# A change to a kernel

A Trainium2 kernel in raw Bass. Each change is traced through the code before it is run; then its result is given, and at the end why.

## The inputs

From the reference program:

~~~python
D_MODEL = 1024
BATCH = 1
SEQ = 1024
DEPTH = 1
DEC_BATCH = 1
DEC_SEQ = 32
PAST_LEN = 128
CHUNK = 64
Q_BLOCK = 128
RMS_EPS = 1e-6
NEG_INF = -1e30
MLA_HEADS = 8
QK_NOPE = 64
QK_ROPE = 32
QK_DIM = QK_NOPE + QK_ROPE
V_DIM = 64
Q_LORA = 256
KV_LORA = 128
ROPE_BASE = 10000.0
ATTN_SCALE = QK_DIM ** -0.5
RWKV_HEADS = 8
RWKV_HEAD = 64
RWKV_DIM = RWKV_HEADS * RWKV_HEAD
W_LORA = 64
A_LORA = 64
G_LORA = 128
LN_X_EPS = 64e-5
N_BRANCH = 2
BRANCH_DIM = 512
MLA_COLS = Q_LORA + KV_LORA + QK_ROPE
RWKV_COLS = 3 * RWKV_DIM + W_LORA + A_LORA + G_LORA
GATE_COLS = N_BRANCH * D_MODEL
IN_COLS = MLA_COLS + RWKV_COLS + GATE_COLS
N_GROUPS = 4
EXPERTS_PER_GROUP = 8
N_EXPERTS = N_GROUPS * EXPERTS_PER_GROUP
EXPERT_FF = 256
TOP_K = 2
MOE_BLOCK = 128
kernel_name = "hybrid_mla_rwkv7_hiermoe_stream_step"
~~~

The reference program's inputs, by name, type and shape:

~~~text
x_prompt: float32 [1, 1024, 1024]
x_sample: float32 [1, 32, 1024]
cache_kv_latent: float32 [1, 1, 128, 128]
cache_k_rope: float32 [1, 1, 128, 32]
state_wkv: float32 [1, 1, 8, 64, 64]
state_shift: float32 [1, 1, 1, 1792]
norm_mix_g: float32 [1, 1024]
w_in: float32 [1, 1024, 4256]
q_norm_g: float32 [1, 256]
w_uq: float32 [1, 256, 8, 96]
kv_norm_g: float32 [1, 128]
w_ukv: float32 [1, 128, 8, 128]
q_head_norm_g: float32 [1, 96]
k_head_norm_g: float32 [1, 96]
rwkv_mu: float32 [1, 1792]
rwkv_w0: float32 [1, 512]
rwkv_w2: float32 [1, 64, 512]
rwkv_a0: float32 [1, 512]
rwkv_a2: float32 [1, 64, 512]
rwkv_g2: float32 [1, 128, 512]
rwkv_k_k: float32 [1, 512]
rwkv_k_a: float32 [1, 512]
rwkv_r_k: float32 [1, 8, 64]
rwkv_lnx_g: float32 [1, 512]
rwkv_lnx_b: float32 [1, 512]
w_out: float32 [1, 2, 512, 1024]
norm_ffn_g: float32 [1, 1024]
w_router_group: float32 [1, 1024, 4]
b_router_group: float32 [1, 4]
w_router_expert: float32 [1, 1024, 4, 8]
b_router_expert: float32 [1, 4, 8]
w_expert_gate: float32 [1, 32, 1024, 256]
w_expert_up: float32 [1, 32, 1024, 256]
w_expert_down: float32 [1, 32, 256, 1024]
~~~

## The kernel

This version passes the check below. Parts that the changes do not touch are left out, as marked.

~~~python
import math
from contextlib import ExitStack
import concourse.bass as bass
from concourse import mybir
F32 = mybir.dt.float32
I32 = mybir.dt.int32
U32 = mybir.dt.uint32
ALU = mybir.AluOpType
ACT = mybir.ActivationFunctionType
AX = mybir.AxisListType.X
P = 128
D = 1024
DC = D // P
SEQ, DEC, PAST = 1024, 32, 128
NPT = SEQ // P
NT = NPT + 1
PAST_TILE = NT
EPS = 1e-6
H, NOPE, ROPE, VD = 8, 64, 32, 64
# ... lines 20 to 24 left out
HB = H // 2
# ... lines 26 to 29 left out
PAIRS = RD // P
# ... lines 31 to 33 left out
NG, EPG, NE, FF = 4, 8, 32, 256
RT = NG + NE
# ... lines 36 to 39 left out
START = 1
class InOrder:
    def __init__(self, eng, sem):
        self.eng, self.sem, self.n = eng, sem, 0
# ... lines 44 to 50 left out
def at(x, t):
    s = x[bass.ds(t, 1)]
    names = "bcdef"[:len(s.shape) - 2]
    return s.rearrange("o a " + " ".join(names) + " -> (o a) " + " ".join(names))
def goes_on(eng, sem):
    eng.sem_inc(sem, 1)
def prime(nc, sems):
    with nc.Block() as block:
        @block.sync
        def _(sp):
            for s in sems:
                sp.sem_inc(s, START)
# ... lines 63 to 68 left out
def spread(ap, shape):
    return ap.broadcast_to(shape)
def inputs_stage(nc, io):
    HK = H * QK // 2
    with ExitStack() as c:
        sb = lambda n, s: c.enter_context(nc.sbuf_tensor("a_" + n, s, F32))
        sems = []
        def sem(n):
            sems.append(c.enter_context(nc.semaphore("a_" + n)))
            return sems[-1]
        banks = [c.enter_context(nc.psum_tensor(f"a_ps{i}", [P, 512], F32)) for i in range(8)]
# ... lines 80 to 84 left out
        ident = sb("ident", [P, P])
# ... lines 86 to 95 left out
        junk = sb("junk", [P, D])
# ... lines 97 to 103 left out
        ms = sb("ms", [P, 2])
# ... lines 105 to 122 left out
        x_in, xT_in, h_stored = ([sem(f"{n}{j}") for j in range(2)] for n in ("x_in", "xT_in", "h_stored"))
# ... lines 124 to 135 left out
            def load_x(t):
                if t >= 2:
                    sp.wait_ge(x_squared, t - 1)
                sp.dma_start(x[t % 2][:], io["x"][t]).then_inc(x_in[t % 2], 16)
# ... lines 140 to 319 left out
            def square(t):
                act.wait_ge(x_in[t % 2], 16 * (t // 2 + 1))
                act.activation(junk[:], x[t % 2][:], ACT.Square, accum_out=rs[:, t:t + 1]).then_inc(x_squared, 1)
            def root(t):
                act.wait_ge(r_ms, t + 1)
                act.activation(rs[:, t:t + 1], rs[:, t:t + 1], ACT.Sqrt).then_inc(r_root, 1)
# ... lines 326 to 404 left out
            def project(t):
                pe.wait_ge(h_ready, t + 1)
                if t >= 1:
                    pe.wait_ge(p1_copied, t)
                for k in range(DC):
                    mm = pe.matmul(banks[P1_BANK][:, 0:MLA], hT[t % 2][:, k, :], w[:, k, :], start=(k == 0), stop=(k == DC - 1))
                mm.then_inc(p1_done, 1)
# ... lines 412 to 468 left out
def mixing(nc, io):
    LEVELS = (2, 4, 8, 16, 32, 64)
    NL = len(LEVELS)
    TURNED = sum(2 * w <= 32 for w in LEVELS)
    UNITS, UW = 4, 512
    ITEMS = UNITS * NT
    LAST = NT - 1
    levels_of = lambda t: NL if t < LAST else sum(w < DEC for w in LEVELS)
    there = lambda t: 0 <= t < NT
    with ExitStack() as c:
        sb = lambda n, s: c.enter_context(nc.sbuf_tensor("b_" + n, s, F32))
        sems = []
        def sem(n):
            sems.append(c.enter_context(nc.semaphore("b_" + n)))
            return sems[-1]
        banks = [c.enter_context(nc.psum_tensor(f"b_ps{i}", [P, 512], F32)) for i in range(8)]
# ... lines 485 to 488 left out
        ident = sb("ident", [P, P])
# ... lines 490 to 493 left out
        causal = sb("causal", [P, 2 * P])
# ... lines 495 to 498 left out
        logits = [sb(f"logits{j}", [P, UW]) for j in range(2)]
# ... lines 500 to 509 left out
        bias = sb("bias", [P, 2])
# ... lines 511 to 521 left out
        T = sb("T", [P, H, P])
# ... lines 523 to 527 left out
        S = [sb(f"S{j}", [P, PAIRS, P]) for j in range(2)]
# ... lines 529 to 547 left out
        CONSTS = 11
        def after(eng, sem, n):
            if n > 0:
                eng.wait_ge(sem, n)
# ... lines 552 to 570 left out
                sp.dma_start(io["gate_d"][tile_of(q), :, unit_of(q), :], logits[q % 2][:]).then_inc(logits_stored[q % 2], 16)
# ... lines 572 to 618 left out
        def _(dve):
# ... lines 620 to 661 left out
            def products(n, p):
# ... lines 663 to 665 left out
                for j in range(2):
                    ins = dve.tensor_tensor(m[:, 2 * p + j], banks[(C0, C1)[j]][:].rearrange("p (a b) -> p a b", a=2),
# ... lines 668 to 676 left out
            def next_state(t):
# ... lines 678 to 685 left out
                ins = dve.tensor_tensor(S_next[:], grown[:], col(wc[t % 3][:], PAIRS), ALU.mult)
# ... lines 687 to 731 left out
            def merge(t, i):
# ... lines 733 to 737 left out
                if i < NL - 1:
                    ins = dve.tensor_tensor(halves(T)[:, :, :, 0, :], halves(T)[:, :, :, 0, :], flat(MERGE), ALU.add)
                if i >= TURNED:
                    ins = dve.tensor_tensor(halves(u)[:, :, :, 1, :], halves(u)[:, :, :, 1, :], flat(MERGE_U), ALU.add)
# ... lines 742 to 781 left out
        def _(act):
# ... lines 783 to 805 left out
            def gate(n):
# ... lines 807 to 833 left out
            def root(t):
                act.wait_ge(var_ready, t + 1)
                act.activation(st[:, 1], st[:, 1], ACT.Sqrt).then_inc(var_root, 1)
# ... lines 837 to 878 left out
        def _(pe):
# ... lines 880 to 909 left out
            def gate(n):
# ... lines 911 to 963 left out
            def state(t):
                real = P if t < LAST else DEC
# ... lines 966 to 982 left out
            def low(t, i):
# ... lines 984 to 987 left out
                for h in range(H):
                    half = T[:, h, :].rearrange("p (j e i) -> p j e i", e=2, i=LEVELS[i])[:, :, 0, :]
# ... lines 990 to 1039 left out
def attention(nc, io, keep):
    STEPS = NT
    with ExitStack() as c:
        sb = lambda n, s: c.enter_context(nc.sbuf_tensor("c_" + n, s, F32))
        sems = []
        def sem(n):
            sems.append(c.enter_context(nc.semaphore("c_" + n)))
            return sems[-1]
# ... lines 1048 to 1051 left out
        ident = sb("ident", [P, P])
# ... lines 1053 to 1061 left out
        (const_in, score_done, score_free, top_ready, exp_done, turn_done, turn_dve, turn_act, probs_free, pv_done, acc_copied,
         total_free, nothing_set, overflow_filled, dve_step) = (sem(n) for n in (
             "const_in score_done score_free top_ready exp_done turn_done turn_dve turn_act probs_free pv_done acc_copied "
             "total_free nothing_set overflow_filled dve_step").split())
        head_in = [sem("head_in0"), sem("head_in1")]
        out_stored = [sem("out_stored0"), sem("out_stored1")]
        nothing = sb("nothing", [P, D])
        prime(nc, [s for s in sems if not s.name.endswith("_step")])
# ... lines 1070 to 1083 left out
        def _(sp):
# ... lines 1085 to 1090 left out
            def body(u, ahead):
                for j in range(2):
                    part = bass.ds(u * 2 + j, 1)
                    sp.dma_start(keep["wo"][:, part, :], io["w_out"][:, part, :]).then_inc(keep["branch_weights_in"], 16)
                    sp.wait_ge(acc_copied, ROUND * u + STEPS * (j + 1) + START)
                    sp.dma_start(io["oa_d"][:, :, bass.ds(u * 2 + j, 1), :].rearrange("t p o n -> p t (o n)"),
                                 out[j][:]).then_inc(out_stored[j], 16)
                    if ahead:
                        load(u + 1, j)
            sp.dma_start(ident[:], io["ident"]).then_inc(const_in, 16)
# ... lines 1101 to 1103 left out
            with sp.Fori(0, OVERFLOW) as n:
                sp.dma_start(at(io["y_d"], n + NE), nothing[:]).then_inc(overflow_filled, 16)
# ... lines 1106 to 1113 left out
        def _(dve):
# ... lines 1115 to 1122 left out
            def body(u, ahead):
                step.lap()
                for p in range(ROUND):
                    b, s, j = p % 2, tile_of(p), head_of(p)
                    n = min(4, len(keys[s]))
                    G = ROUND * u + p
                    dve.wait_ge(turn_done, 2 * G + 1 + START)
                    dve.wait_ge(pv_done, G + START)
                    if s < NPT:
                        dve.tensor_copy(probsT[:, 0:n, :], turned[0][:, 0:n * P].rearrange("p (a b) -> p a b", b=P)).then_inc(turn_dve, 1)
                    else:
                        step(dve.tensor_copy(probsT[:, 0, :], turned[0][:, 0:P]))
                        dve.tensor_copy(probsT[0:DEC, 1, :], turned[0][0:DEC, P:2 * P]).then_inc(turn_dve, 1)
                    if p + 2 < ROUND + ahead:
                        maximum(u, p + 2)
                    dve.wait_ge(exp_done, G + 1 + START)
                    dve.wait_ge(acc_copied, G + START)
                    step(dve.reciprocal(inv[:], total[:, b:b + 1]))
                    dve.sem_inc(total_free, 1)
                    if s == 0:
                        dve.wait_ge(out_stored[j], 16 * u + START)
                    dve.wait_ge(pv_done, G + 1 + START)
                    dve.tensor_scalar(out[j][:, s, :], acc[:, 0:VD], inv[:, 0:1], None, ALU.mult).then_inc(acc_copied, 1)
            maximum(0, 0)
            maximum(0, 1)
            rounds(dve, body)
        @block.scalar
        def _(act):
# ... lines 1151 to 1153 left out
            def exponential(u, p):
# ... lines 1155 to 1159 left out
                act.activation(probs[b][:, 0:width[s]], score[b][:].rearrange("p a n -> p (a n)")[:, 0:width[s]],
                               ACT.Exp, bias=top[:, b:b + 1], accum_out=total[:, b:b + 1]).then_inc(exp_done, 1)
                act.wait_ge(exp_done, G + 1 + START)
                act.sem_inc(score_free, 1)
            def body(u, ahead):
                for p in range(ROUND):
                    if p + 1 < ROUND + ahead:
                        exponential(u, p + 1)
                    n = len(keys[tile_of(p)])
                    G = ROUND * u + p
                    if n > 4:
                        act.wait_ge(turn_done, 2 * G + 2 + START)
                        act.wait_ge(pv_done, G + START)
                        act.activation(probsT[:, 4:n, :], turned[1][:, 0:(n - 4) * P], ACT.Copy).then_inc(turn_act, 1)
            exponential(0, 0)
            rounds(act, body)
        @block.tensor
        def _(pe):
# ... lines 1178 to 1192 left out
            def body(u, ahead):
                for p in range(ROUND):
# ... lines 1195 to 1201 left out
                    for n, (_, m) in enumerate(keys[s]):
                        mm = pe.transpose(turned[n // 4][0:m, n % 4 * P:(n % 4 + 1) * P], probs[b][:, n * P:n * P + m], ident[:])
# ... lines 1204 to 1208 left out
                    pe.wait_ge(turn_dve, G + 1 + START)
                    if wide:
                        pe.wait_ge(turn_act, wide_before(u, p) + 1 + START)
                    pe.sem_inc(probs_free, 1)
                    pe.wait_ge(acc_copied, G + START)
                    for n, (k, m) in enumerate(keys[s]):
                        mm = pe.matmul(acc[:, 0:VD], probsT[0:m, n, :], v[j][0:m, k, :], start=(n == 0), stop=(n == len(keys[s]) - 1))
                    mm.then_inc(pv_done, 1)
            scores(0, 0)
            scores(0, 1)
            rounds(pe, body)
def merge(nc, io, keep):
    UNITS = 4
    with ExitStack() as c:
        sb = lambda n, s, d=F32: c.enter_context(nc.sbuf_tensor("d_" + n, s, d))
        sems = []
        def sem(n):
            sems.append(c.enter_context(nc.semaphore("d_" + n)))
            return sems[-1]
        banks = [c.enter_context(nc.psum_tensor(f"d_ps{i}", [P, 512], F32)) for i in range(8)]
        wo = keep["wo"]
        wr = sb("wr", [P, DC, RT])
        br = sb("br", [P, RT])
        ident = sb("ident", [P, P])
        before = sb("before", [P, P])
        ones = sb("ones", [P, P])
# ... lines 1235 to 1249 stand in the diff
        gtop = sb("gtop", [P, 8])
# ... lines 1251 to 1323 stand in the diff
            pool.memset(gpad[:], -BIG)
            pool.memset(run[:], 0.0).then_inc(set_done, 1)
# ... lines 1326 to 1502 stand in the diff
def slots(nc, io, keep):
    BLOCKS = NE + OVERFLOW + 2
    NBMAX = -(-(SEQ + DEC) // CAP)
    with ExitStack() as c:
        sb = lambda n, s, d=F32: c.enter_context(nc.sbuf_tensor("e_" + n, s, d))
        sems = []
        def sem(n):
            sems.append(c.enter_context(nc.semaphore("e_" + n)))
            return sems[-1]
        more = sb("more", [P, NE])
        bounds = sb("bounds", [P, NBMAX - 1])
        gt = sb("gt", [P, NE, NBMAX - 1])
        upto = sb("upto", [P, NE])
        one = sb("one", [P, NE])
        base = sb("base", [P, NE])
        count_up = sb("count_up", [P, NE])
        owned = sb("owned", [P, OVERFLOW, NE])
        q = sb("q", [P, NT, 2])
        ge = sb("ge", [P, NT, 2, NBMAX - 1])
        hb = sb("hb", [P, NT, 2, NE])
        bb = sb("bb", [P, NT, 2])
        over = sb("over", [P, NT, 2])
        place = sb("place", [P, NT, 2])
        fixed = sb("fixed", [P, 2, NT, 2])
        zeros = sb("zeros", [P, BLOCKS], I32)
        token = sb("token", [P, NT], I32)
        table = [[sb(f"table{t}_{k}", [P, 1], I32) for k in range(2)] for t in range(NT)]
        tf = sb("tf", [P, NT, 2])
        run, route, row_of, plan = keep["run"], keep["route"], keep["row_of"], keep["plan"]
        planf = sb("planf", [P, OVERFLOW + 1])
        consts_in, set_done, dve_step, ready = (sem(n) for n in ("consts_in", "set_done", "dve_step", "ready"))
        table_set, scattered = keep["gathered"]["table_set"], keep["gathered"]["scattered"]
        prime(nc, [s for s in sems if not s.name.endswith("_step")] + list(keep["weights_in"].values()))
        block = c.enter_context(nc.Block())
        @block.sync
        def _(sp):
            sp.dma_start(count_up[:], io["count_up"].partition_broadcast(P)).then_inc(consts_in, 16)
            sp.dma_start(fixed[:], io["fixed"]).then_inc(consts_in, 16)
            sp.dma_start(token[:], io["token"]).then_inc(consts_in, 16)
# ... lines 1542 to 1545 left out
        def _(pool):
            pool.memset(one[:], 1.0).then_inc(set_done, 1)
            pool.memset(zeros[:], 0).then_inc(set_done, 1)
            pool.wait_ge(set_done, 2 + START)
            pool.dma_start(io["table_d"].rearrange("(p n) o -> p (n o)", p=P), zeros[:]).then_inc(table_set, 16)
            pool.wait_ge(table_set, 16)
            pool.wait_ge(consts_in, 48 + START)
            pool.wait_ge(ready, 1 + START)
            for t in range(NT):
                for k in range(2):
                    pool.indirect_dma_start(io["table_d"], bass.IndirectOffsetOnAxis(ap=table[t][k][:, 0:1], axis=0),
# ... lines 1557 to 1559 left out
        def _(dve):
            step = InOrder(dve, dve_step)
            dve.wait_ge(consts_in, 48 + START)
            dve.wait_ge(set_done, 2 + START)
            step(dve.tensor_scalar(bounds[:], count_up[:, 0:NBMAX - 1], float(CAP), float(CAP), ALU.mult, ALU.add))
            step(dve.tensor_tensor(gt[:], spread(run[:].unsqueeze(2), [P, NE, NBMAX - 1]),
                                   spread(bounds[:].unsqueeze(1), [P, NE, NBMAX - 1]), ALU.is_gt))
            step(dve.tensor_reduce(more[:], gt[:], AX, ALU.add))
            step(dve.tensor_tensor_scan(upto[:], one[:], more[:], 0.0, ALU.mult, ALU.add))
            step(dve.tensor_tensor(base[:], upto[:], more[:], ALU.subtract))
            pos, ex = route[:, :, 2 * NE + 2:2 * NE + 4], route[:, :, 2 * NE:2 * NE + 2]
            for k in range(2):
                step(dve.tensor_tensor(ge[:, :, k, :], spread(pos[:, :, k].unsqueeze(2), [P, NT, NBMAX - 1]),
                                       spread(bounds[:].unsqueeze(1), [P, NT, NBMAX - 1]), ALU.is_ge))
            step(dve.tensor_reduce(q[:], ge[:], AX, ALU.add))
            step(dve.scalar_tensor_tensor(place[:], q[:], -float(CAP), pos, ALU.mult, ALU.add))
            for k in range(2):
                step(dve.tensor_tensor(hb[:, :, k, :], route[:, :, NE * k:NE * k + NE],
                                       spread(base[:].unsqueeze(1), [P, NT, NE]), ALU.mult))
# ... lines 1579 to 1581 left out
            step(dve.tensor_tensor(bb[:], bb[:], ex, ALU.subtract))
# ... lines 1583 to 1587 left out
            for t in range(NT):
                for k in range(2):
                    ins = dve.tensor_copy(table[t][k][:], tf[:, t, k:k + 1])
            ins.then_inc(ready, 1)
            step(dve.scalar_tensor_tensor(bb[:], bb[:], float(CAP), place[:], ALU.mult, ALU.add))
            step(dve.tensor_tensor(bb[:], bb[:], fixed[:, 0], ALU.mult))
            for t in range(NT):
                for k in range(2):
                    ins = dve.tensor_copy(row_of[t][k][:], bb[:, t, k:k + 1])
            step(ins)
            step(dve.tensor_tensor(owned[:], spread(upto[:].unsqueeze(1), [P, OVERFLOW, NE]),
                                   spread(count_up[:, 0:OVERFLOW].unsqueeze(2), [P, OVERFLOW, NE]), ALU.is_le))
# ... lines 1600 to 1603 left out
def experts(nc, io, keep):
    BLOCKS = NE + OVERFLOW + 2
    with ExitStack() as c:
        sb = lambda n, s, d=F32: c.enter_context(nc.sbuf_tensor("f_" + n, s, d))
        sems = []
        def sem(n):
            sems.append(c.enter_context(nc.semaphore("f_" + n)))
            return sems[-1]
        ps = lambda n: c.enter_context(nc.psum_tensor("f_" + n, [P, 512], F32))
        ident = sb("ident", [P, P])
# ... lines 1614 to 1629 left out
        const_in, tokens_in = sem("const_in"), sem("tokens_in")
        s = {n: sem(n) for n in names}
        o = {n: sem("o_" + n) for n in names + ["up_in0", "down_in0"]}
# ... lines 1633 to 1635 left out
        prime(nc, [s for s in sems if not s.name.endswith("_step")])
        block = c.enter_context(nc.Block())
        def gather(pool, s, n, b, free, blk):
            if free is not None:
                pool.wait_ge(s["turn_done"], free + START)
            pool.tensor_copy(index[b][:], tokens[:, bass.ds(blk, 1)]).then_inc(s["index_set"], 1)
            pool.wait_ge(s["index_set"], n + 1 + START)
            goes_on(pool, s["index_seen"])
            pool.indirect_dma_start(xg[b][:], None, io["h2_d"].rearrange("t p n -> (t p) n"),
                                    bass.IndirectOffsetOnAxis(ap=index[b][:, 0:1], axis=0)).then_inc(s["x_in" + str(b)], 16)
        def turn(pe, s, n, b, m):
            pe.wait_ge(s["x_in" + str(b)], 16 * (m + 1))
# ... lines 1648 to 1667 left out
        def project(pe, s, n, wb, m):
            pe.wait_ge(s["midT_copied"], n + 1 + START)
            pe.wait_ge(s["down_in" + str(wb)], 16 * (m + 1) + START)
            pe.wait_ge(s["y_dve"], n + START)
            pe.wait_ge(s["y_act"], n + START)
            for h in range(2):
                for k in range(2):
                    mm = pe.matmul(down[h][:], midT[:, k, :], wd[wb][:, k, 512 * h:512 * h + 512], start=(k == 0), stop=(k == 1))
            mm.then_inc(s["down_done"], 1)
        def copy_turned(eng, copy, s, n, b, free, half, flag):
            eng.wait_ge(s["turn_done"], n + 1 + START)
            if free is not None:
                eng.wait_ge(s["up_done"], free + START)
            copy(xT[b][:, 4 * half:4 * half + 4, :], turned[half][:].rearrange("p (a b) -> p a b", b=P)).then_inc(s[flag], 1)
        def middle(dve, step, s, n, b):
            step.lap()
            dve.wait_ge(s["sig_done"], n + 1 + START)
# ... lines 1685 to 1691 left out
        def copy_y(eng, copy, s, n, b, m, half, flag):
            eng.wait_ge(s["down_done"], n + 1 + START)
            eng.wait_ge(s["y_stored" + str(b)], 16 * m + START)
            copy(y[b][:, 512 * half:512 * half + 512], down[half][:]).then_inc(s[flag], 1)
        def sigmoid(act, s, n, b):
            act.wait_ge(s["up_done"], n + 1 + START)
            act.wait_ge(s["mid_ready"], n + START)
            act.activation(sg[:], hidden[b][:, 0:FF], ACT.Sigmoid).then_inc(s["sig_done"], 1)
# ... lines 1700 to 1719 left out
        def _(sp):
            def body(u, j, ahead):
                e = u * WB + j
                if ahead:
                    sp.wait_ge(s["up_done"], e + 1 + START)
                    sp.dma_start(wgu[j][:], at(io["w_gate_up"], e + WB)).then_inc(s["up_in" + str(j)], 16)
                    sp.wait_ge(s["down_done"], e + 1 + START)
                    sp.dma_start(wd[j][:], at(io["w_down"], e + WB)).then_inc(s["down_in" + str(j)], 16)
                store(sp, s, e, j % 2, e)
# ... lines 1729 to 1741 left out
        def _(pool):
            def body(u, j, ahead):
                if j + 2 < WB + ahead:
                    gather(pool, s, u * WB + j + 2, j % 2, u * WB + j + 1, u * WB + j + 2)
# ... lines 1746 to 1751 left out
        def _(dve):
            step = InOrder(dve, s["dve_step"])
            def body(u, j, ahead):
                e = u * WB + j
                middle(dve, step, s, e, j % 2)
                copy_mid(dve, s, e)
                if j + 2 < WB + ahead:
                    copy_turned(dve, dve.tensor_copy, s, e + 2, j % 2, e + 1, 1, "turn_dve")
                copy_y(dve, dve.tensor_copy, s, e, j % 2, (WB // 2) * u + j // 2, 1, "y_dve")
# ... lines 1761 to 1770 left out
        def _(act):
            copy = lambda dst, src: act.activation(dst, src, ACT.Copy)
            def body(u, j, ahead):
                e = u * WB + j
                sigmoid(act, s, e, j % 2)
                if j + 2 < WB + ahead:
                    copy_turned(act, copy, s, e + 2, j % 2, e + 1, 0, "turn_act")
                copy_y(act, copy, s, e, j % 2, (WB // 2) * u + j // 2, 0, "y_act")
# ... lines 1779 to 1787 left out
        def _(pe):
            def body(u, j, ahead):
                e = u * WB + j
                if j + 1 < WB + ahead:
                    up(pe, s, e + 1, (j + 1) % 2, (j + 1) % WB, u + (j + 1) // WB, e)
                turn_mid(pe, s, e)
                if j + 2 < WB + ahead:
                    turn(pe, s, e + 2, j % 2, (WB // 2) * u + j // 2 + 1)
                project(pe, s, e, j, u)
# ... lines 1797 to 1807 left out
def combine(nc, io, keep):
    with ExitStack() as c:
        sb = lambda n, s, d=F32: c.enter_context(nc.sbuf_tensor("g_" + n, s, d))
        sems = []
        def sem(n):
            sems.append(c.enter_context(nc.semaphore("g_" + n)))
            return sems[-1]
        x = [sb(f"x{i}", [P, D]) for i in range(3)]
        ys = [[sb(f"y{i}_{k}", [P, D]) for k in range(2)] for i in range(3)]
        x_in = [sem(f"x_in{i}") for i in range(3)]
        y_in = [keep["gathered"][f"y_in{i}"] for i in range(3)]
        first_added, x_ready, stored = sem("first_added"), sem("x_ready"), sem("stored")
        route, row_of = keep["route"], keep["row_of"]
        y_rows = io["y_d"].rearrange("b p n -> (b p) n")
        prime(nc, [s for s in sems if not s.name.endswith("_step")])
# ... lines 1823 to 1838 left out
        def _(dve):
            for t in range(NT):
# ... lines 1841 to 1843 left out
                xt = x[t % 3]
# ... lines 1845 to 1855 left out
def layer(nc, io):
    with ExitStack() as c:
        sb = lambda n, s, d=F32: c.enter_context(nc.sbuf_tensor(n, s, d))
# ... lines 1859 to 1863 left out
        keep = dict(
            run=sb("run", [P, NE]),
            route=sb("route", [P, NT, 2 * NE + 6]),
# ... lines 1867 to 1870 left out
        with ExitStack() as upto_merge:
            keep["wo"] = upto_merge.enter_context(nc.sbuf_tensor("wo", [P, 2 * HB, D], F32))
# ... lines 1873 to 1883 left out
def lay_out(inputs):
# ... lines 1885 to 1892 left out
    pos = np.concatenate([np.arange(SEQ), PAST + np.arange(P), np.arange(P)]).astype(np.float32)
# ... lines 1894 to 1913 left out
    return dict(
# ... lines 1915 to 1926 left out
        causal=np.concatenate([r < f, r <= f], axis=1).astype(np.float32),
# ... lines 1928 to 1930 left out
        w_router=chunks(np.ascontiguousarray(np.concatenate(
            [i["w_router_group"][0], i["w_router_expert"][0].reshape(D, NE)], axis=1))),
        b_router=np.concatenate([i["b_router_group"][0], i["b_router_expert"][0].reshape(-1)]),
        norm_ffn_g=i["norm_ffn_g"][0], count_up=np.arange(NE, dtype=np.float32),
        real=(r < DEC).astype(np.float32), fixed=fixed,
# ... lines 1936 to 1949 left out
    io = {n: nc.dram_tensor(n, a.shape, mybir.dt.from_np(a.dtype), kind="ExternalInput").ap() for n, a in arrays.items()}
    for n, s in OUTPUTS.items():
        io[n] = nc.dram_tensor(n, s, F32, kind="ExternalOutput").ap()
    for n, s in SCRATCH.items():
        io[n] = nc.dram_tensor(n, s, F32, kind="Internal").ap()
# ... lines 1955 to 1968 left out
~~~

## The check

Each version is built for the chip and then run in the instruction-level simulator with its race detector on. The run must end, and the outputs must be finite and agree with the reference within bounds. A version can fail by a data race, a semaphore race, a deadlock, NaN or inf, wrong values, a read of memory that it has not written, or a refusal by the build. The simulator fills memory that was never written with NaN and refuses most reads of bytes that still belong to an earlier tile.

## Change 1, to the kernel above

~~~diff
--- before.py
+++ after.py
@@ -1235,15 +1235,14 @@
         g_ffn = sb("g_ffn", [P, D])
         count_up = sb("count_up", [P, NE])
         real = sb("real", [P, 1])
-        logits = [sb(f"logits{j}", [P, UNITS, 512]) for j in range(2)]
-        o = sb("o", [P, 2, H * VD])
-        x = sb("x", [P, D])
-        oT = sb("oT", [P, 2 * HB, P])
-        gate = sb("gate", [P, UNITS, 512])
-        mixed = sb("mixed", [P, 512])
+        gate = [sb(f"gate{j}", [P, UNITS, 512]) for j in range(2)]
+        o = [sb(f"o{j}", [P, 2, H * VD]) for j in range(2)]
+        x = [sb(f"x{j}", [P, D]) for j in range(3)]
+        oT = [sb(f"oT{j}", [P, 2 * HB, P]) for j in range(2)]
+        mixed = [sb(f"mixed{j}", [P, 512]) for j in range(2)]
         junk = sb("junk", [P, D])
-        ms = sb("ms", [P, 1])
-        h2 = sb("h2", [P, D])
+        ms = sb("ms", [P, NT])
+        h2 = [sb(f"h2{j}", [P, D]) for j in range(2)]
         h2T = sb("h2T", [P, DC, P])
         lg = sb("lg", [P, RT])
         gpad = sb("gpad", [P, 8])
@@ -1251,73 +1250,75 @@
         gidx = sb("gidx", [P, 8], U32)
         etop = sb("etop", [P, 8])
         eidx = sb("eidx", [P, 8], U32)
-        small = sb("small", [P, 8])
+        small = [sb(f"small{j}", [P, 8]) for j in range(2)]
         gexp = sb("gexp", [P, NG])
         pen = sb("pen", [P, NG])
         el = sb("el", [P, NE])
-        rec = sb("rec", [P, 2 * NE + 6])
         both = sb("both", [P, NE])
         pos = sb("pos", [P, NE])
         prod = sb("prod", [P, 2, NE])
-        hot = rec[:, 0:2 * NE].rearrange("p (k e) -> p k e", k=2)
         run, route = keep["run"], keep["route"]
-        (consts_in, set_done, o_in, x_in, oT_done, oT_copied, sig_done, proj_done, mixed_done, x_done, x_sq,
-         ms_ready, rms_root, h2_ready, h2T_done, h2T_copied, lg_done, neg_top, g_sum, d_ready, d_sig, both_ready, count_done,
-         counted, x_stored, h2_stored, dve_step) = (sem(n) for n in (
-             "consts_in set_done o_in x_in oT_done oT_copied sig_done proj_done mixed_done x_done x_sq "
-             "ms_ready rms_root h2_ready h2T_done h2T_copied lg_done neg_top g_sum d_ready d_sig both_ready count_done "
-             "counted x_stored h2_stored dve_step").split())
-        logits_in = [sem("logits_in0"), sem("logits_in1")]
-        prime(nc, [s for s in sems if not s.name.endswith("_step")])
+        hot = lambda n: route[:, n, 0:2 * NE].rearrange("p (k e) -> p k e", k=2)
+        (consts_in, set_done, oT_done, oT_copied, sig_done, proj_done, mixed_done, x_done, x_sq,
+         ms_ready, rms_root, h2_ready, h2T_done, h2T_copied, lg_done, lg_copied, neg_top, g_sum, d_ready, d_sig, both_ready,
+         count_done, counted, dve_step) = (sem(n) for n in (
+             "consts_in set_done oT_done oT_copied sig_done proj_done mixed_done x_done x_sq "
+             "ms_ready rms_root h2_ready h2T_done h2T_copied lg_done lg_copied neg_top g_sum d_ready d_sig both_ready "
+             "count_done counted dve_step").split())
+        logits_in, o_in, h2_stored = ([sem(f"{n}{j}") for j in range(2)] for n in ("logits_in", "o_in", "h2_stored"))
+        x_in, x_stored = ([sem(f"{n}{j}") for j in range(3)] for n in ("x_in", "x_stored"))
+        c.callback(give_back, nc, sems)
         block = c.enter_context(nc.Block())
         CONSTS = 7
         branch = lambda u: u % 2
         half = lambda u: slice(u // 2 * 512, u // 2 * 512 + 512)
+        def after(eng, sem, n):
+            if n > 0:
+                eng.wait_ge(sem, n)
         @block.sync
         def _(sp):
-            consts = ((wr[:], io["w_router"]),
-                      (br[:], io["b_router"].partition_broadcast(P)), (ident[:], io["ident"]),
-                      (before[:], io["causal"][:, 0:P]), (g_ffn[:], io["norm_ffn_g"].partition_broadcast(P)),
-                      (count_up[:], io["count_up"].partition_broadcast(P)), (real[:], io["real"]))
             def load_o(t):
-                sp.dma_start(o[:, 0, :], at(io["oa_d"], t).rearrange("p h d -> p (h d)")).then_inc(o_in, 16)
-                sp.dma_start(o[:, 1, :], at(io["ob_d"], t).rearrange("p h d -> p (h d)")).then_inc(o_in, 16)
+                after(sp, oT_done, t - 1)
+                sp.dma_start(o[t % 2][:, 0, :], io["oa_d"][t].rearrange("p h d -> p (h d)")).then_inc(o_in[t % 2], 16)
+                sp.dma_start(o[t % 2][:, 1, :], io["ob_d"][t].rearrange("p h d -> p (h d)")).then_inc(o_in[t % 2], 16)
             def load_logits(t):
-                sp.dma_start(logits[t % 2][:], io["gate_d"][t]).then_inc(logits_in[t % 2], 16)
+                after(sp, x_done, t - 1)
+                sp.dma_start(gate[t % 2][:], io["gate_d"][t]).then_inc(logits_in[t % 2], 16)
             def load_x(t):
-                sp.dma_start(x[:], at(io["x"], t)).then_inc(x_in, 16)
+                after(sp, x_stored[t % 3], 16 * (t // 3))
+                after(sp, h2_ready, t - 2)
+                sp.dma_start(x[t % 3][:], io["x"][t]).then_inc(x_in[t % 3], 16)
             def store_x(n):
-                sp.wait_ge(x_done, n + 1 + START)
-                sp.dma_start(at(io["x2_d"], n), x[:]).then_inc(x_stored, 16)
+                sp.wait_ge(x_done, n + 1)
+                sp.dma_start(io["x2_d"][n], x[n % 3][:]).then_inc(x_stored[n % 3], 16)
             def store_h2(n):
-                sp.wait_ge(h2_ready, n + 1 + START)
-                sp.dma_start(at(io["h2_d"], n), h2[:]).then_inc(h2_stored, 16)
-            def body(n, more):
-                store_x(n)
-                if more:
-                    sp.wait_ge(oT_done, n + 2 + START)
-                    load_o(n + 2)
-                store_h2(n)
-                sp.wait_ge(x_stored, 16 * (n + 1) + START)
-                load_x(n + 1)
-                if more:
-                    sp.wait_ge(sig_done, UNITS * (n + 1) + START)
-                    load_logits(n + 2)
-            for dst, src in consts:
-                sp.dma_start(dst, src).then_inc(consts_in, 16)
+                sp.wait_ge(h2_ready, n + 1)
+                sp.dma_start(io["h2_d"][n], h2[n % 2][:]).then_inc(h2_stored[n % 2], 16)
+            sp.dma_start(ident[:], io["ident"]).then_inc(consts_in, 16)
             load_o(0)
             load_logits(0)
             load_x(0)
+            load_o(1)
             load_logits(1)
-            sp.wait_ge(oT_done, 1 + START)
-            load_o(1)
-            for n in range(NT - 2):
-                body(n, True)
-            body(NT - 2, False)
-            store_x(NT - 1)
-            store_h2(NT - 1)
-            sp.wait_ge(x_stored, 16 * NT + START)
-            sp.wait_ge(h2_stored, 16 * NT + START)
+            load_x(1)
+            for dst, src in ((wr[:], io["w_router"]), (br[:], io["b_router"].partition_broadcast(P)),
+                             (before[:], io["causal"][:, 0:P]), (g_ffn[:], io["norm_ffn_g"].partition_broadcast(P)),
+                             (count_up[:], io["count_up"].partition_broadcast(P)), (real[:], io["real"])):
+                sp.dma_start(dst, src).then_inc(consts_in, 16)
+            load_x(2)
+            for t in range(NT):
+                if t + 2 < NT:
+                    load_o(t + 2)
+                store_x(t)
+                if t + 2 < NT:
+                    load_logits(t + 2)
+                store_h2(t)
+                if t + 3 < NT:
+                    load_x(t + 3)
+            for j in range(3):
+                sp.wait_ge(x_stored[j], 16 * (NT // 3))
+            for j in range(2):
+                sp.wait_ge(h2_stored[j], 16 * ((NT + 1 - j) // 2))
         @block.gpsimd
         def _(pool):
             pool.memset(ones[:], 1.0)
@@ -1326,177 +1327,190 @@
         @block.vector
         def _(dve):
             step = InOrder(dve, dve_step)
-            dve.wait_ge(consts_in, 16 * CONSTS + START)
-            dve.wait_ge(set_done, 1 + START)
             def copy_oT(t):
-                dve.wait_ge(oT_done, t + 1 + START)
-                dve.wait_ge(proj_done, UNITS * t + START)
-                dve.tensor_copy(oT[:, HB:, :], banks[1][:].rearrange("p (a b) -> p a b", b=P)).then_inc(oT_copied, 1)
+                dve.wait_ge(oT_done, t + 1)
+                after(dve, proj_done, UNITS * (t - 1))
+                dve.tensor_copy(oT[t % 2][:, HB:, :], banks[1][:].rearrange("p (a b) -> p a b", b=P)).then_inc(oT_copied, 1)
             def unit(t, u):
+                xt, m = x[t % 3], mixed[u % 2]
                 if u == 0:
-                    dve.wait_ge(x_in, 16 * (t + 1) + START)
-                dve.wait_ge(sig_done, UNITS * t + u + 1 + START)
-                dve.wait_ge(proj_done, UNITS * t + u + 1 + START)
-                dve.tensor_tensor(mixed[:], gate[:, u, :], banks[4 + u % 2][:], ALU.mult).then_inc(mixed_done, 1)
-                dve.wait_ge(mixed_done, UNITS * t + u + 1 + START)
-                ins = dve.tensor_tensor(x[:, half(u)], x[:, half(u)], mixed[:], ALU.add)
+                    dve.wait_ge(x_in[t % 3], 16 * (t // 3 + 1))
+                    dve.wait_ge(sig_done, t + 1)
+                dve.wait_ge(proj_done, UNITS * t + u + 1)
+                dve.tensor_tensor(m[:], gate[t % 2][:, u, :], banks[2 + u][:], ALU.mult).then_inc(mixed_done, 1)
+                dve.wait_ge(mixed_done, UNITS * t + u + 1)
+                ins = dve.tensor_tensor(xt[:, half(u)], xt[:, half(u)], m[:], ALU.add)
                 if u == UNITS - 1:
                     ins.then_inc(x_done, 1)
                 else:
                     step(ins)
             def norm(n):
-                dve.wait_ge(x_sq, n + 1 + START)
-                dve.tensor_scalar(ms[:], ms[:], 1.0 / D, EPS, ALU.mult, ALU.add).then_inc(ms_ready, 1)
-                dve.wait_ge(rms_root, n + 1 + START)
-                step(dve.reciprocal(ms[:], ms[:]))
-                dve.wait_ge(h2_stored, 16 * n + START)
-                dve.wait_ge(h2T_done, n + START)
-                dve.scalar_tensor_tensor(h2[:], x[:], ms[:, 0:1], g_ffn[:], ALU.mult, ALU.mult).then_inc(h2_ready, 1)
+                col = ms[:, n:n + 1]
+                dve.wait_ge(x_sq, n + 1)
+                dve.tensor_scalar(col, col, 1.0 / D, EPS, ALU.mult, ALU.add).then_inc(ms_ready, 1)
+                dve.wait_ge(rms_root, n + 1)
+                step(dve.reciprocal(col, col))
+                after(dve, h2_stored[n % 2], 16 * (n // 2))
+                after(dve, h2T_done, n - 1)
+                dve.scalar_tensor_tensor(h2[n % 2][:], x[n % 3][:], col, g_ffn[:], ALU.mult, ALU.mult).then_inc(h2_ready, 1)
             def copy_h2T(n):
-                dve.wait_ge(h2T_done, n + 1 + START)
+                dve.wait_ge(h2T_done, n + 1)
                 dve.tensor_copy(h2T[:, 4:, :], banks[7][:].rearrange("p (a b) -> p a b", b=P)).then_inc(h2T_copied, 1)
-            def choose(n, last):
-                dve.wait_ge(lg_done, n + 1 + START)
-                step(dve.tensor_tensor(lg[:], banks[6][:, 0:RT], br[:], ALU.add))
+            def choose(n):
+                sm = small[n % 2]
+                rec = route[:, n, :]
+                dve.wait_ge(lg_done, n + 1)
+                dve.tensor_tensor(lg[:], banks[6][:, 0:RT], br[:], ALU.add).then_inc(lg_copied, 1)
+                dve.wait_ge(lg_copied, n + 1)
                 step(dve.tensor_copy(gpad[:, 0:NG], lg[:, 0:NG]))
                 step(dve.max(gtop[:], gpad[:]))
-                dve.tensor_scalar(small[:, 0:1], gtop[:, 0:1], -1.0, None, ALU.mult).then_inc(neg_top, 1)
+                dve.tensor_scalar(sm[:, 0:1], gtop[:, 0:1], -1.0, None, ALU.mult).then_inc(neg_top, 1)
                 step(dve.max_index(gidx[:], gtop[:], gpad[:]))
-                step(dve.tensor_copy(small[:, 2:3], gidx[:, 0:1]))
-                step(dve.tensor_scalar(pen[:], count_up[:, 0:NG], small[:, 2:3], None, ALU.is_equal))
+                step(dve.tensor_copy(sm[:, 2:3], gidx[:, 0:1]))
+                step(dve.tensor_scalar(pen[:], count_up[:, 0:NG], sm[:, 2:3], None, ALU.is_equal))
                 step(dve.tensor_scalar(pen[:], pen[:], BIG, -BIG, ALU.mult, ALU.add))
                 step(dve.tensor_tensor(el[:].rearrange("p (g e) -> p g e", g=NG), lg[:, NG:].rearrange("p (g e) -> p g e", g=NG),
                                        spread(pen[:].unsqueeze(2), [P, NG, EPG]), ALU.add))
                 step(dve.max(etop[:], el[:]))
                 step(dve.max_index(eidx[:], etop[:], el[:]))
-                step(dve.tensor_tensor(small[:, 4:5], etop[:, 0:1], etop[:, 1:2], ALU.subtract))
-                dve.tensor_scalar(small[:, 5:6], small[:, 4:5], -1.0, None, ALU.mult).then_inc(d_ready, 1)
+                step(dve.tensor_tensor(sm[:, 4:5], etop[:, 0:1], etop[:, 1:2], ALU.subtract))
+                dve.tensor_scalar(sm[:, 5:6], sm[:, 4:5], -1.0, None, ALU.mult).then_inc(d_ready, 1)
                 step(dve.tensor_copy(rec[:, 2 * NE:2 * NE + 2], eidx[:, 0:2]))
                 for k in range(2):
-                    step(dve.tensor_scalar(hot[:, k, :], count_up[:], rec[:, 2 * NE + k:2 * NE + k + 1], None, ALU.is_equal))
-                    if last:
-                        step(dve.tensor_scalar(hot[:, k, :], hot[:, k, :], real[:, 0:1], None, ALU.mult))
-                dve.tensor_tensor(both[:], hot[:, 0, :], hot[:, 1, :], ALU.add).then_inc(both_ready, 1)
+                    ins = dve.tensor_scalar(hot(n)[:, k, :], count_up[:], rec[:, 2 * NE + k:2 * NE + k + 1], None, ALU.is_equal)
+                step(ins)
+                if n == NT - 1:
+                    for k in range(2):
+                        ins = dve.tensor_scalar(hot(n)[:, k, :], hot(n)[:, k, :], real[:, 0:1], None, ALU.mult)
+                    step(ins)
+                dve.tensor_tensor(both[:], hot(n)[:, 0, :], hot(n)[:, 1, :], ALU.add).then_inc(both_ready, 1)
             def record(n):
-                dve.wait_ge(g_sum, n + 1 + START)
-                step(dve.reciprocal(small[:, 3:4], small[:, 1:2]))
-                dve.wait_ge(d_sig, n + 1 + START)
-                step(dve.tensor_scalar(rec[:, 2 * NE + 4:], small[:, 6:8], small[:, 3:4], None, ALU.mult))
-                dve.wait_ge(count_done, n + 1 + START)
+                sm = small[n % 2]
+                rec = route[:, n, :]
+                dve.wait_ge(g_sum, n + 1)
+                step(dve.reciprocal(sm[:, 3:4], sm[:, 1:2]))
+                dve.wait_ge(d_sig, n + 1)
+                dve.tensor_scalar(rec[:, 2 * NE + 4:], sm[:, 6:8], sm[:, 3:4], None, ALU.mult)
+                dve.wait_ge(count_done, n + 1)
                 step(dve.tensor_tensor(pos[:], banks[7][:, 0:NE], run[:], ALU.add))
                 dve.tensor_tensor(run[:], banks[7][:, NE:2 * NE], run[:], ALU.add).then_inc(counted, 1)
-                step(dve.tensor_tensor(prod[:], hot, spread(pos[:].unsqueeze(1), [P, 2, NE]), ALU.mult))
+                step(dve.tensor_tensor(prod[:], hot(n), spread(pos[:].unsqueeze(1), [P, 2, NE]), ALU.mult))
                 step(dve.tensor_reduce(rec[:, 2 * NE + 2:2 * NE + 4], prod[:], AX, ALU.add))
-                dve.wait_ge(counted, n + 1 + START)
-                step(dve.tensor_copy(route[:, bass.ds(n, 1), :].rearrange("p o n -> p (o n)"), rec[:]))
+                dve.wait_ge(counted, n + 1)
             copy_oT(0)
-            for u in range(UNITS):
-                unit(0, u)
-            for n in range(NT - 1):
+            dve.wait_ge(consts_in, 16 * CONSTS)
+            dve.wait_ge(set_done, 1)
+            for t in range(NT):
                 step.lap()
-                copy_oT(n + 1)
-                norm(n)
-                copy_h2T(n)
-                unit(n + 1, 0)
-                choose(n, False)
-                unit(n + 1, 1)
-                record(n)
-                unit(n + 1, 2)
-                unit(n + 1, 3)
+                if t >= 1:
+                    norm(t - 1)
+                unit(t, 0)
+                if t >= 2:
+                    record(t - 2)
+                unit(t, 1)
+                if t >= 1:
+                    copy_h2T(t - 1)
+                if t + 1 < NT:
+                    copy_oT(t + 1)
+                unit(t, 2)
+                if t >= 1:
+                    choose(t - 1)
+                unit(t, 3)
             norm(NT - 1)
+            record(NT - 2)
             copy_h2T(NT - 1)
-            choose(NT - 1, True)
+            choose(NT - 1)
             record(NT - 1)
         @block.scalar
         def _(act):
             def copy_oT(t):
-                act.wait_ge(oT_done, t + 1 + START)
-                act.wait_ge(proj_done, UNITS * t + START)
-                act.activation(oT[:, 0:HB, :], banks[0][:].rearrange("p (a b) -> p a b", b=P), ACT.Copy).then_inc(oT_copied, 1)
-            def sigmoid(t, u):
-                act.wait_ge(logits_in[t % 2], 16 * (t // 2 + 1) + START)
-                act.wait_ge(x_done, t + START)
-                act.activation(gate[:, u, :], logits[t % 2][:, u, :], ACT.Sigmoid).then_inc(sig_done, 1)
-            def square(n):
-                act.wait_ge(x_done, n + 1 + START)
-                act.wait_ge(h2_ready, n + START)
-                act.activation(junk[:], x[:], ACT.Square, accum_out=ms[:]).then_inc(x_sq, 1)
-            def root(n):
-                act.wait_ge(ms_ready, n + 1 + START)
-                act.activation(ms[:], ms[:], ACT.Sqrt).then_inc(rms_root, 1)
+                act.wait_ge(oT_done, t + 1)
+                after(act, proj_done, UNITS * (t - 1))
+                act.activation(oT[t % 2][:, 0:HB, :], banks[0][:].rearrange("p (a b) -> p a b", b=P), ACT.Copy).then_inc(oT_copied, 1)
+            def sigmoid(t):
+                act.wait_ge(logits_in[t % 2], 16 * (t // 2 + 1))
+                act.activation(gate[t % 2][:], gate[t % 2][:], ACT.Sigmoid).then_inc(sig_done, 1)
+            def norm(n):
+                act.wait_ge(x_done, n + 1)
+                act.activation(junk[:], x[n % 3][:], ACT.Square, accum_out=ms[:, n:n + 1]).then_inc(x_sq, 1)
+                act.wait_ge(ms_ready, n + 1)
+                act.activation(ms[:, n:n + 1], ms[:, n:n + 1], ACT.Sqrt).then_inc(rms_root, 1)
             def copy_h2T(n):
-                act.wait_ge(h2T_done, n + 1 + START)
+                act.wait_ge(h2T_done, n + 1)
                 act.activation(h2T[:, 0:4, :], banks[6][:].rearrange("p (a b) -> p a b", b=P), ACT.Copy).then_inc(h2T_copied, 1)
             def weights(n):
-                act.wait_ge(d_ready, n + 1 + START)
-                act.activation(small[:, 6:8], small[:, 4:6], ACT.Sigmoid).then_inc(d_sig, 1)
-                act.wait_ge(neg_top, n + 1 + START)
-                act.wait_ge(g_sum, n + START)
-                act.activation(gexp[:], lg[:, 0:NG], ACT.Exp, bias=small[:, 0:1], accum_out=small[:, 1:2]).then_inc(g_sum, 1)
+                sm = small[n % 2]
+                act.wait_ge(d_ready, n + 1)
+                act.activation(sm[:, 6:8], sm[:, 4:6], ACT.Sigmoid).then_inc(d_sig, 1)
+                act.wait_ge(neg_top, n + 1)
+                act.activation(gexp[:], lg[:, 0:NG], ACT.Exp, bias=sm[:, 0:1], accum_out=sm[:, 1:2]).then_inc(g_sum, 1)
             copy_oT(0)
-            for u in range(UNITS):
-                sigmoid(0, u)
-            for n in range(NT - 1):
-                square(n)
-                copy_oT(n + 1)
-                root(n)
-                sigmoid(n + 1, 0)
-                copy_h2T(n)
-                sigmoid(n + 1, 1)
-                weights(n)
-                sigmoid(n + 1, 2)
-                sigmoid(n + 1, 3)
-            square(NT - 1)
-            root(NT - 1)
+            sigmoid(0)
+            for t in range(NT):
+                if t >= 1:
+                    norm(t - 1)
+                if t + 1 < NT:
+                    sigmoid(t + 1)
+                if t >= 1:
+                    copy_h2T(t - 1)
+                if t + 1 < NT:
+                    copy_oT(t + 1)
+                if t >= 1:
+                    weights(t - 1)
+            norm(NT - 1)
             copy_h2T(NT - 1)
             weights(NT - 1)
         @block.tensor
         def _(pe):
-            pe.wait_ge(consts_in, 16 * CONSTS + START)
+            pe.wait_ge(consts_in, 16 * CONSTS)
             pe.wait_ge(keep["branch_weights_in"], 16 * H)
-            pe.wait_ge(set_done, 1 + START)
+            pe.wait_ge(set_done, 1)
             def turn_o(t):
-                pe.wait_ge(o_in, 32 * (t + 1) + START)
-                pe.wait_ge(oT_copied, 2 * t + START)
+                pe.wait_ge(o_in[t % 2], 32 * (t // 2 + 1))
+                after(pe, oT_copied, 2 * t)
                 for b in range(2):
                     for k in range(HB):
-                        mm = pe.transpose(banks[b][:, k * P:(k + 1) * P], o[:, b, k * P:(k + 1) * P], ident[:])
+                        mm = pe.transpose(banks[b][:, k * P:(k + 1) * P], o[t % 2][:, b, k * P:(k + 1) * P], ident[:])
                 mm.then_inc(oT_done, 1)
             def project(t, u):
-                pe.wait_ge(oT_copied, 2 * (t + 1) + START)
-                pe.wait_ge(mixed_done, UNITS * t + (u - 1 if u >= 2 else 0) + START)
+                pe.wait_ge(oT_copied, 2 * (t + 1))
+                after(pe, mixed_done, UNITS * (t - 1) + u + 1)
                 for k in range(HB):
-                    mm = pe.matmul(banks[4 + u % 2][:], oT[:, HB * branch(u) + k, :], wo[:, HB * branch(u) + k, half(u)],
+                    mm = pe.matmul(banks[2 + u][:], oT[t % 2][:, HB * branch(u) + k, :], wo[:, HB * branch(u) + k, half(u)],
                                    start=(k == 0), stop=(k == HB - 1))
                 mm.then_inc(proj_done, 1)
             def turn_h2(n):
-                pe.wait_ge(h2_ready, n + 1 + START)
-                pe.wait_ge(counted, n + START)
+                pe.wait_ge(h2_ready, n + 1)
+                after(pe, counted, n - 1)
+                after(pe, lg_copied, n)
                 for k in range(DC):
-                    mm = pe.transpose(banks[6 + k // 4][:, k % 4 * P:(k % 4 + 1) * P], h2[:, k * P:(k + 1) * P], ident[:])
+                    mm = pe.transpose(banks[6 + k // 4][:, k % 4 * P:(k % 4 + 1) * P], h2[n % 2][:, k * P:(k + 1) * P], ident[:])
                 mm.then_inc(h2T_done, 1)
             def router(n):
-                pe.wait_ge(h2T_copied, 2 * (n + 1) + START)
+                pe.wait_ge(h2T_copied, 2 * (n + 1))
                 for k in range(DC):
                     mm = pe.matmul(banks[6][:, 0:RT], h2T[:, k, :], wr[:, k, :], start=(k == 0), stop=(k == DC - 1))
                 mm.then_inc(lg_done, 1)
             def count(n):
-                pe.wait_ge(both_ready, n + 1 + START)
+                pe.wait_ge(both_ready, n + 1)
+                pe.wait_ge(h2T_copied, 2 * (n + 1))
                 pe.matmul(banks[7][:, 0:NE], before[:], both[:], start=True, stop=True)
                 pe.matmul(banks[7][:, NE:2 * NE], ones[:], both[:], start=True, stop=True).then_inc(count_done, 1)
             turn_o(0)
-            for u in range(UNITS):
-                project(0, u)
-            for n in range(NT - 1):
-                t = n + 1
-                turn_o(t)
+            for t in range(NT):
                 project(t, 0)
-                turn_h2(n)
+                if t >= 2:
+                    count(t - 2)
                 project(t, 1)
-                router(n)
+                if t >= 1:
+                    turn_h2(t - 1)
+                if t + 1 < NT:
+                    turn_o(t + 1)
                 project(t, 2)
+                if t >= 1:
+                    router(t - 1)
                 project(t, 3)
-                count(n)
+            count(NT - 2)
             turn_h2(NT - 1)
             router(NT - 1)
             count(NT - 1)
~~~

### Trace

1. The hunks, in the diff's order.
   - Buffers: `gate`, `o`, `oT`, `mixed`, `h2` and `small` become pairs and `x` becomes a triple. `logits` goes, `ms` gets a column per tile, and `rec` becomes `route[:, n, :]`.
   - Semaphores: `lg_copied` is new; `logits_in`, `o_in`, `h2_stored` come in pairs, `x_in`, `x_stored` in threes. `prime` gives way to `c.callback(give_back, nc, sems)`, and `+ START` goes from the waits.
   - SP: loads and stores are re-ordered, and the loads carry `after` waits.
   - DVE: `record(t - 2)` now sits in trip t after `unit(t, 0)`, and `choose(t - 1)` near the end of the trip.
   - ACT: one sigmoid per tile, in place; `norm` joins square and root.
   - PE: `project` uses banks 2 to 5; `count(t - 2)` runs before `turn_h2(t - 1)`; the waits of `turn_h2` change.

2. Start values. Without priming, the first waits need zero, and each count has lost exactly START. `inputs_stage` already waits without START (`act.wait_ge(r_ms, t + 1)`). The body of `give_back` is left out, so nothing is built on it. The callback is registered before the block is entered, so it runs after the block exits and before the semaphores are released. `consts_in` gets 1 + 6 = 7 DMAs, which agrees with CONSTS and the wait for 112.

3. Are the SP reloads safe?
   - `load_o(2)` waits oT_done >= 1, so tile 0's transposes out of `o[0]` are done. In general oT_done >= t-1 covers tile t-2.
   - `load_logits(2)` waits x_done >= 1, after tile 0's last use of `gate[0]`; the sigmoid lies before it through sig_done.
   - `load_x(3)` waits x_stored[0] >= 16 and h2_ready >= 1, which cover the store and both readers in norm(0). The last, `load_x(8)`, waits x_stored[2] >= 32 (tiles 2 and 5) and h2_ready >= 6.
   - Final waits: x_stored needs 48 for three tiles each; h2_stored needs 80 and 64. The totals match 9 tiles.

4. Can SP block the others? In trip t it stops at `store_h2(t)`, which needs norm(t) in DVE trip t+1. DVE trip t needs o(t+1), gate(t) and x(t); ACT trip t needs gate(t+1). All were issued by SP trip t-1 or earlier. At t = 4, o(5) and gate(5) were issued in trip 3, x(4) in trip 1. No cycle appears here.

5. Projection banks. `project(t, u)` writes bank 2+u after mixed_done >= 4(t-1)+u+1, which is the count after tile t-1's unit u has read that bank. At t=1, u=0 this is 1. The writes to `oT[t % 2]` wait proj_done >= 4(t-1), so tile t-2's projections are finished. At t=2 this is 4. Closed. `mixed[u % 2]` is reread only by DVE, whose intervening step or completion waits cover units two apart.

6. Small tiles. `choose(t-1)` rewrites `lg` in trip t; ACT's Exp on tile t-2 reads `lg` and raises g_sum to t-1, which record(t-2) awaited earlier in that trip. `both` is likewise protected by count_done. Bank 6 is rewritten by turn_h2(n) after lg_copied >= n, so choose(n-1) has taken its logits. `router` and `count` wait h2T_copied >= 2(n+1), so both halves of the turned tile are out before they write banks 6 and 7.

7. Bank 7. It holds the second half of the turned h2 and then the counts. Its readers are copy_h2T and `record`:
   `step(dve.tensor_tensor(pos[:], banks[7][:, 0:NE], run[:], ALU.add))`, then the `run` add, which does `.then_inc(counted, 1)`. So counted = m+1 once record(m) has read. The next writer is turn_h2(n), which waits `after(pe, counted, n - 1)`; that covers record(n-2). Which count lies in bank 7 when turn_h2(n) comes?

8. PE trip t issues project(t,0), count(t-2), project(t,1), turn_h2(t-1). With n = t-1, the count just written is count(n-1), read by record(n-1), and only counted >= n would cover it. At t=2: count(0) writes bank 7, then turn_h2(1) asks for counted >= 0, which `after` omits. Does another wait order record(0) first?
   - h2_ready >= 2 comes from norm(1), at the head of DVE trip 2, before `unit(2, 0)` and `record(0)`.
   - lg_copied >= 1 comes from choose(0) in DVE trip 1.
   - project(2,1) waits oT_copied >= 6 and mixed_done >= 6, both from trip 1.
   None lies after record(0).

9. Middle and last trips. At t=5, turn_h2(4) asks counted >= 3, record(2), while count(3) awaits record(3). In the tail, count(7) is followed by turn_h2(8) with counted >= 7, record(6); DVE runs norm(8) first and then record(7). The gap stands on every trip from t=2. The old wait was `counted, n + START`, one higher after removing START.

10. What overlaps. turn_h2(1) with k = 4 to 7 writes `banks[7]` columns 0 to 511; record(0) reads columns 0 to 63 on DVE, after its wait for count_done. The Trainium skill's PSUM page says a TensorE write and a VectorE access in one bank and quadrant at once raise a collision, and that the hardware does not arbitrate. PE's in-order matmuls order count(0) before the transposes, but say nothing about DVE's reads. If the transposes land first, the counts are also wrong.

11. Space. The two-deep buffers grow the stage by about 14 KiB per partition; the kept tensors are partly left out, so no total can be formed.

12. Weighing. The missing order on bank 7 holds on every schedule from trip 2, since no chain leads from record(n-1) to turn_h2(n). Wrong values are a timing-dependent consequence. The other reuses traced are covered. The forecast is a data race between PE's transposes and DVE's count reads in bank 7.

Verdict before the run: it fails with a data race (chance of passing: 4 in 100).

### Result

The version failed with a data race.

~~~text
PsumBankConflict: PSUM bank conflict (core 0): DVE READ(d_ps7) and the earlier PE WRITE(d_ps7) both use PSUM bank 7, partitions 0-31, and nothing orders them: the earlier instruction is PE instruction #4156 and engine DVE is only synchronized with PE instructions through #4144.
Prior Instruction I-10225 :  PE Matmult out=[dt.float32@d_ps7_set+384:[[512, 128], [1, 128]]] in=[dt.float32@d_ident_set:[[128, 128], [1, 128]], dt.float32@d_h21_set+896:[[1024, 128], [1, 128]]] start_tensor_calc=True stop_tensor_calc=True is_transpose=True tile_size=(128, 128) tile_position=(0, 0)  update:S[d_h2T_done]++1
Current Instruction I-9362 : DVE TensorTensor wait:S[d_count_done]>=1 out=[dt.float32@d_pos_set:[[32, 128], [1, 32]]] in=[dt.float32@d_ps7_set:[[512, 128], [1, 32]], dt.float32@run_set:[[32, 128], [1, 32]]] op=AluOpType.add  update:S[d_dve_step]++1
~~~

## Trying a fix

Step 8 found it: I-9362 is record(0)'s `pos` read of d_ps7, waiting d_count_done>=1, and I-10225 is a turn_h2(1) transpose, PE #4156, while DVE knows PE only through #4144. The wait must ask counted >= n; the other bank reuses printed are covered.

~~~diff
--- before.py
+++ after.py
@@ -1482,5 +1482,5 @@
             def turn_h2(n):
                 pe.wait_ge(h2_ready, n + 1)
-                after(pe, counted, n - 1)
+                after(pe, counted, n)
                 after(pe, lg_copied, n)
                 for k in range(DC):
~~~

With counted >= n, both reads of record(n-1) precede turn_h2(n), the tail included. No cycle arises: record(n-1) needs only count(n-1), unit(n+1, 0) and the previous trip's weights, all ahead of the wait in PE's order. At n = 0 the wait is absent, at n = 8 it asks for 8 records. The left-out body of `give_back`, the space total and a hidden second fault remain as smaller risks. Chance of passing: 90 in 100.

The patched version passed the check.

The run confirms that counted >= n orders both DVE reads of `record(n-1)` ahead of `turn_h2(n)`; the patched version was not run on a chip. The wait is a cure. It gives up the unsafe overlap of the transposes into bank 7 (k = 4 to 7) with `record(n-1)`. It also holds back those into bank 6 (k = 0 to 3), which stand behind the same wait. The forecast's "needs only count(n-1), unit(n+1, 0) and the previous trip's weights" fails in the tail: there `record(7)` follows `norm(8)`, and no `unit(9, 0)` exists. On the other trips too `norm(n)` stands before `record(n-1)` in DVE's order, and the weights run on ACT; what these need from PE lies ahead of the wait, so no cycle arises.

## Why change 1 failed

The deciding rule comes from the Trainium skill's PSUM page: a TensorE write and a VectorE access to one bank and quadrant must be ordered. Before the change, `pe.wait_ge(counted, n + START)` in `turn_h2` gave that order. By that page a run on the chip would give a collision error and wrong data if the two overlap. Transposes that land earlier would overwrite the counts (not run).

The trace in hindsight. The forecast was right, by the right cause: steps 7 to 9 decided it, matching each `counted` wait to the count then standing in bank 7. Step 2 was false where it said that each count has lost exactly START: several lost more, among them the deciding `counted`, which went from `n + START` to `n - 1`, as step 9 saw. Step 2 left the body of `give_back` open and step 11 left the space total open. The failing version was built and ran as far as the conflict, and the patched version passed with the same buffers, so neither doubt was a fault for this check.

To carry over. When a change moves a reader or a writer of a PSUM bank, or alters a wait between them, recount for each writer of that bank which tile's data stands there and whether some chain of waits orders that tile's last read before the write.
